# A change to a kernel

A Trainium2 kernel in Tile. Each change is traced through the code before it is run; then its result is given, and at the end why.

## The inputs

From the reference program:

~~~python
D_MODEL = 1024
BATCH = 1
SEQ = 2048
DEPTH = 1
CHUNK = 64
SSD_HEADS = 16
SSD_HEAD_DIM = 64
SSD_INNER = SSD_HEADS * SSD_HEAD_DIM
SSD_GROUPS = 2
SSD_STATE = 128
SSD_CONV = 4
SSD_SCAN_CHUNK = CHUNK
CONV_DIM = SSD_INNER + 2 * SSD_GROUPS * SSD_STATE
SB_HEADS = 16
SB_HEAD_DIM = 64
SB_INNER = SB_HEADS * SB_HEAD_DIM
SB_BLOCK = 128
N_BRANCH = 2
IN_SIZES = (SSD_INNER, CONV_DIM, SSD_HEADS, SB_INNER, SB_INNER, SB_INNER, SB_INNER, N_BRANCH * D_MODEL)
IN_COLS = sum(IN_SIZES)
EPS = 1e-6
kernel_name = "hybrid_ssd_stickbreaking_gated_block"
_drawn_inputs = setup_inputs
def setup_inputs(seed: int = 0) -> dict:
    key = jax.random.key(seed)
    ks = jax.random.split(key, 16)
    f32 = jnp.float32
    x = jax.random.normal(ks[0], (BATCH, SEQ, D_MODEL), f32)
    norm_pre = 1.0 + 0.05 * jax.random.normal(ks[1], (DEPTH, D_MODEL), f32)
    w_in = jax.random.normal(ks[2], (DEPTH, D_MODEL, IN_COLS), f32) * D_MODEL ** -0.5
    b_gate = 0.02 * jax.random.normal(ks[3], (DEPTH, N_BRANCH * D_MODEL), f32)
    conv_w = jax.random.normal(ks[4], (DEPTH, SSD_CONV, CONV_DIM), f32) * SSD_CONV ** -0.5
    conv_b = 0.02 * jax.random.normal(ks[5], (DEPTH, CONV_DIM), f32)
    u = jax.random.uniform(ks[6], (DEPTH, SSD_HEADS), f32)
    dt0 = jnp.exp(u * (math.log(0.1) - math.log(0.001)) + math.log(0.001))
    dt_bias = dt0 + jnp.log(-jnp.expm1(-dt0))
    a_log = jnp.log(jax.random.uniform(ks[7], (DEPTH, SSD_HEADS), f32, 1.0, 16.0))
    d_skip = 1.0 + 0.05 * jax.random.normal(ks[8], (DEPTH, SSD_HEADS), f32)
    ssd_norm = 1.0 + 0.05 * jax.random.normal(ks[9], (DEPTH, SSD_INNER), f32)
    w_ssd_proj = jax.random.normal(ks[10], (DEPTH, SSD_INNER, D_MODEL), f32) * SSD_INNER ** -0.5
    w_sb_proj = jax.random.normal(ks[11], (DEPTH, SB_INNER, D_MODEL), f32) * SB_INNER ** -0.5
    w_out = jax.random.normal(ks[12], (DEPTH, D_MODEL, D_MODEL), f32) * D_MODEL ** -0.5
    norm_post = 1.0 + 0.05 * jax.random.normal(ks[13], (DEPTH, D_MODEL), f32)
    return {"x": x, "norm_pre": norm_pre, "w_in": w_in, "b_gate": b_gate,
            "conv_w": conv_w, "conv_b": conv_b, "dt_bias": dt_bias, "a_log": a_log,
            "d_skip": d_skip, "ssd_norm": ssd_norm, "w_ssd_proj": w_ssd_proj,
            "w_sb_proj": w_sb_proj, "w_out": w_out, "norm_post": norm_post}
def setup_inputs(seed=0):
    import zlib
    import numpy as np
    out = dict(_drawn_inputs(seed))
    spreads = {}
    factors = {'b_gate': 8.0, 'conv_b': 2.862, 'd_skip': 3.058}
    for name, (base, spread) in spreads.items():
        noise = np.random.default_rng([zlib.crc32(name.encode()), seed]).standard_normal(out[name].shape)
        drawn = base * np.exp(spread * noise) if base else spread * noise
        out[name] = __import__('jax').numpy.asarray(drawn.astype(out[name].dtype))
    for name, factor in factors.items():
        out[name] = (out[name] * factor).astype(out[name].dtype)
    return out
~~~

## The kernel

This version passes the check below.

~~~python
import heapq
from contextlib import ExitStack
import concourse.bass as bass
import concourse.tile as tile
from concourse import mybir
from concourse._compat import with_exitstack
from concourse.masks import make_identity
F32 = mybir.dt.float32
F32R = mybir.dt.float32r
BF16 = mybir.dt.bfloat16
I32 = mybir.dt.int32
AF = mybir.ActivationFunctionType
ALU = mybir.AluOpType
PSUM = bass.MemoryType.PSUM
DRAM = bass.MemoryType.DRAM
P = 128
D = 1024
KT = D // P
TB = 512
HEADS = 16
HD = 64
EPS = 1e-6
WARM = 24
FW = (0.8, 0.9, 1.0, 1.0, 1.1, 1.2)
COL_Z = 0
COL_X = 1024
COL_B = 2048
COL_C = 2304
COL_DT = 2560
COL_Q = 2576
COL_K = 3600
COL_V = 4624
COL_ZSB = 5648
COL_G = 6672
ROW_NP = 0
ROW_BG = 8
ROW_CW = 24
ROW_CB = 72
ROW_SN = 84
NROW = 92
@with_exitstack
def hybrid_kernel(ctx, tc, x, norm_pre, w_in, b_gate, conv_w, conv_b, dt_bias, a_log, d_skip,
                  ssd_norm, w_ssd_proj, w_sb_proj, w_out, norm_post, out, dbg=None):
    nc = tc.nc
    L = x.shape[1]
    NTB = L // TB
    NCH = L // P
    CPB = TB // P
    x, w_in, out = x[0], w_in[0], out[0]
    w_ssd, w_sb, w_o = w_ssd_proj[0], w_sb_proj[0], w_out[0]
    last_pe = [None]
    def chain(i):
        if last_pe[0] is not None:
            tc.add_manual_dep(
                i.ins, last_pe[0].ins.name,
                mybir.DependencyInfo(mybir.DependencyClass.NoSync, mybir.DependencyReason.DATA),
                reason="order of the tensor engine")
        last_pe[0] = i
    def matmul(*a, **k):
        chain(nc.tensor.matmul(*a, **k))
    def transpose(*a):
        chain(nc.tensor.transpose(*a))
    def opened(*a, **k):
        cm = tc.tile_pool(*a, **k)
        return cm.__enter__(), lambda: cm.__exit__(None, None, None)
    cst = ctx.enter_context(tc.tile_pool(name="cst", bufs=1))
    drp = ctx.enter_context(tc.tile_pool(name="drp", bufs=1, space=DRAM))
    pp, close_pp = opened(name="pp", bufs=2, space=PSUM)
    ident = cst.tile([P, P], F32, name="ident")
    make_identity(nc, ident)
    tri = cst.tile([P, P], F32, name="tri")
    nc.gpsimd.memset(tri, 1.0)
    nc.gpsimd.affine_select(out=tri, in_=tri, compare_op=ALU.is_ge, fill=0.0, base=0,
                            pattern=[[1, P]], channel_multiplier=-1)
    ones = cst.tile([P, P], F32, name="ones")
    nc.vector.memset(ones, 1.0)
    pv = cst.tile([P, NROW], F32, name="pv")
    dsk = cst.tile([P, HEADS // 2], F32, name="dsk")
    def newton_rsqrt(v, y, t):
        nc.vector.tensor_single_scalar(t.bitcast(I32), v.bitcast(I32), 1, op=ALU.logical_shift_right)
        nc.vector.tensor_scalar(y.bitcast(I32), t.bitcast(I32), -1.0, 1597463007.0,
                                op0=ALU.mult, op1=ALU.add)
        for _ in range(3):
            nc.vector.tensor_mul(t, y, y)
            nc.vector.scalar_tensor_tensor(t, t, -0.5, v, op0=ALU.mult, op1=ALU.mult)
            nc.vector.scalar_tensor_tensor(y, t, 1.5, y, op0=ALU.add, op1=ALU.mult)
    kst = [drp.tile([P, L], F32, name=f"kst{h}") for h in range(HEADS)]
    qst = [drp.tile([P, L], F32, name=f"qst{h}") for h in range(HEADS)]
    vst = [drp.tile([L, 4, P], F32, name=f"vst{i}") for i in range(HEADS // 4)]
    csd = drp.tile([HEADS, L], F32, name="csd")
    ytd = [drp.tile([D, TB], F32, name=f"ytd{t}") for t in range(NTB)]
    otd = [drp.tile([D, TB], F32, name=f"otd{t}") for t in range(NTB)]
    zsd = [drp.tile([D, TB], F32, name=f"zsd{t}") for t in range(NTB)]
    gtd = [drp.tile([2 * D, TB], F32, name=f"gtd{t}") for t in range(NTB)]
    hp, close_hp = opened(name="hp", bufs=8)
    def big(dtype, name):
        return hp.tile([P, KT, TB], dtype, name=name, tag="h", bufs=8)
    hh, hl = [], []
    KH = KT // 2
    def prep_w(pool, bufs, src, col0, eng=None):
        hi, lo = [], []
        for half in range(2):
            raw = pool.tile([P, KH, P], F32, name="wraw", tag="wraw", bufs=2)
            nc.sync.dma_start(
                raw, src[half * KH * P:(half + 1) * KH * P, col0:col0 + P].rearrange("(k p) c -> p k c", p=P))
            h = pool.tile([P, KH, P], F32R, name="whi", tag="whi", bufs=bufs)
            nc.scalar.copy(h, raw)
            l = pool.tile([P, KH, P], F32R, name="wlo", tag="wlo", bufs=bufs)
            (eng or nc.vector).tensor_tensor(l, raw, h.bitcast(F32), op=ALU.subtract)
            hi.append(h)
            lo.append(l)
        return hi, lo
    def product(ps, w, sh, sl):
        hi, lo = w
        for k in range(KT):
            wh, wl = hi[k // KH][:, k % KH, :], lo[k // KH][:, k % KH, :]
            matmul(ps, wh, sh[:, k, :], start=(k == 0), stop=False)
            yield
            matmul(ps, wh, sl[:, k, :], start=False, stop=False)
            yield
            matmul(ps, wl, sh[:, k, :], start=False, stop=(k == KT - 1))
            yield
    def proj(w, tb, done):
        ps = pp.tile([P, TB], F32, name="proj", tag="pp")
        yield from product(ps, w, hh[tb], hl[tb])
        done(ps)
    clock = [0, 0]
    events = []
    def later(delay, fn):
        clock[1] += 1
        heapq.heappush(events, (clock[0] + delay, clock[1], fn))
    def run(gen):
        for _ in gen:
            clock[0] += 1
            while events and events[0][0] <= clock[0]:
                heapq.heappop(events)[2]()
    def flush():
        while events:
            heapq.heappop(events)[2]()
    def stage_qk(i, tb, hlt):
        c0 = COL_DT + i * P
        r = max(0, COL_Q - c0)
        while r < P:
            ch = c0 + r - COL_Q
            dst, ch = (qst, ch) if ch < D else (kst, ch - D)
            head, d0 = ch // HD, ch % HD
            n = min(HD - d0, P - r)
            dr = dst[head].rearrange("(s d) t -> d s t", s=2)
            nc.sync.dma_start(dr[d0:d0 + n, :, tb * TB:(tb + 1) * TB], hlt[r:r + n].bitcast(F32))
            r += n
    def done_qk(pool, i, tb, nb=2):
        def done(ps):
            hlt = pool.tile([P, 2, TB], F32R, name="hlt", tag="hlt", bufs=nb)
            nc.scalar.copy(hlt[:, 0, :], ps)
            nc.vector.tensor_sub(hlt[:, 1, :], ps, hlt[:, 0, :].bitcast(F32))
            stage_qk(i, tb, hlt)
        return done
    def done_z(j, tb):
        def done(ps):
            z = gz.tile([P, TB], F32, name="zb", tag="gz", bufs=2)
            nc.scalar.activation(z, ps, AF.Sigmoid)
            nc.vector.tensor_mul(z, z, ps)
            nc.sync.dma_start(zsd[tb][j * P:(j + 1) * P, :], z)
        return done
    def done_g(j, tb):
        def done(ps):
            z = gz.tile([P, TB], F32, name="zb", tag="gz", bufs=2)
            nc.scalar.activation(z, ps, AF.Sigmoid, bias=pv[:, ROW_BG + j:ROW_BG + j + 1])
            nc.sync.dma_start(gtd[tb][j * P:(j + 1) * P, :], z)
        return done
    wa, close_wa = opened(name="wa", bufs=2)
    WA = 4
    gz, close_gz = opened(name="gz", bufs=2)
    def prep_a(col0, eng=None):
        return prep_w(wa, WA, w_in, col0, eng)
    scn, close_scn = opened(name="sc", bufs=1)
    dtn = scn.tile([P, HEADS, NCH], F32, name="dtn")
    csn = scn.tile([P, HEADS, NCH], F32, name="csn")
    dec = scn.tile([P, HEADS, NCH], F32, name="dec")
    el = scn.tile([P, HEADS, NCH], F32, name="el")
    ev, close_ev = opened(name="ev", bufs=2)
    with tc.tile_pool(name="p0", bufs=2) as p0, tc.tile_pool(name="p0p", bufs=1, space=PSUM) as p0p:
        def load_x(tb):
            ts = []
            for c in range(CPB):
                xt = p0.tile([P, D], F32, name="xt", tag="xt", bufs=8)
                nc.sync.dma_start(xt, x[(tb * CPB + c) * P:(tb * CPB + c + 1) * P, :])
                ts.append(xt)
            return ts
        nc.scalar.square(pv[:, 0:1], ones[:, 0:1])
        xs0 = load_x(0)
        pvr = p0.tile([NROW, P], F32, name="pvr", bufs=1)
        nc.scalar.dma_start(pvr[ROW_NP:ROW_NP + 8], norm_pre.rearrange("o (r c) -> (o r) c", c=P))
        nc.scalar.dma_start(pvr[ROW_BG:ROW_BG + 16], b_gate.rearrange("o (r c) -> (o r) c", c=P))
        nc.scalar.dma_start(pvr[ROW_CW:ROW_CW + 48], conv_w.rearrange("o i (r c) -> (o i r) c", c=P))
        nc.scalar.dma_start(pvr[ROW_CB:ROW_CB + 12], conv_b.rearrange("o (r c) -> (o r) c", c=P))
        nc.scalar.dma_start(pvr[ROW_SN:ROW_SN + 8], ssd_norm.rearrange("o (r c) -> (o r) c", c=P))
        warm = p0p.tile([P, TB], F32, name="warm", tag="xtp", bufs=3)
        for _ in range(WARM):
            matmul(warm[:, :P], ones, ones, start=True, stop=True)
        def per_head(t):
            return t.unsqueeze(2).to_broadcast([P, HEADS, NCH])
        dps = p0p.tile([P, NCH, HEADS], F32, name="dps", tag="dps", bufs=1)
        def done_dt(tb):
            stage = done_qk(ev, 0, tb)
            def done(ps):
                dtr = p0.tile([HEADS, TB], F32, name="dtr", tag="dtr", bufs=2)
                nc.vector.tensor_copy(dtr, ps[:HEADS])
                stage(ps)
                def tr():
                    for c in range(CPB):
                        transpose(dps[:, tb * CPB + c, :], dtr[:, c * P:(c + 1) * P], ident[:HEADS, :HEADS])
                later(12, tr)
            return done
        def normalize(xs):
            for c0 in range(0, CPB, 2):
                ss, v, r, t = (p0.tile([P, 2], F32, name=n, tag=n, bufs=4) for n in ("ss", "v", "r", "t"))
                for c in range(2):
                    sq = p0.tile([P, D], F32, name="sq", tag="sq", bufs=1)
                    nc.scalar.activation(sq, xs[c0 + c], AF.Square, accum_out=ss[:, c:c + 1])
                with tc.high_priority():
                    nc.vector.tensor_scalar(v, ss, 1.0 / D, EPS, op0=ALU.mult, op1=ALU.add)
                    newton_rsqrt(v, r, t)
                for c in range(2):
                    nc.vector.tensor_scalar_mul(xs[c0 + c], xs[c0 + c], r[:, c:c + 1])
        def turn(tb, xs, k):
            ps = p0p.tile([P, TB], F32, name="xtp", tag="xtp", bufs=3)
            for c in range(CPB):
                transpose(ps[:, c * P:(c + 1) * P], xs[c][:, k * P:(k + 1) * P], ident)
            g = pv[:, ROW_NP + k:ROW_NP + k + 1]
            nc.scalar.mul(hh[tb][:, k, :], ps, g)
            nc.vector.scalar_tensor_tensor(hl[tb][:, k, :], ps, g, hh[tb][:, k, :].bitcast(F32),
                                           op0=ALU.mult, op1=ALU.subtract)
        hh += [big(F32R, f"hh{tb}") for tb in range(NTB)]
        hl += [big(F32R, f"hl{tb}") for tb in range(NTB)]
        normalize(xs0)
        w0 = prep_a(COL_DT, nc.gpsimd)
        pvp = pp.tile([P, TB], F32, name="pvp", tag="pp")
        transpose(pvp[:, :NROW], pvr, ident[:NROW, :NROW])
        nc.vector.tensor_copy(pv, pvp[:, :NROW])
        dsk_r = p0.tile([P, HEADS], F32, name="dsk_r", bufs=1)
        nc.sync.dma_start(dsk_r, d_skip.to_broadcast([P, HEADS]))
        dsk_v = dsk_r.rearrange("p (j two) -> p j two", two=2)
        nc.vector.tensor_copy(dsk[0:HD], dsk_v[0:HD, :, 0])
        nc.vector.tensor_copy(dsk[HD:P], dsk_v[HD:P, :, 1])
        bias = p0.tile([P, HEADS], F32, name="bias", bufs=1)
        nc.sync.dma_start(bias, dt_bias.to_broadcast([P, HEADS]))
        arow = p0.tile([P, HEADS], F32, name="arow", bufs=1)
        nc.sync.dma_start(arow, a_log.to_broadcast([P, HEADS]))
        nc.scalar.activation(arow, arow, AF.Exp)
        nc.vector.tensor_scalar_mul(arow, arow, -1.0)
        for k in range(KT):
            turn(0, xs0, k)
        w1 = prep_a(COL_DT + P)
        for tb in range(NTB):
            if tb + 1 < NTB:
                xs = load_x(tb + 1)
                normalize(xs)
                for k in range(KT):
                    later(6 + 5 * k, lambda tb=tb, xs=xs, k=k: turn(tb + 1, xs, k))
            run(proj(w0, tb, done_dt(tb)))
            run(proj(w1, tb, done_qk(ev, 1, tb)))
        w8 = prep_a(COL_DT + 8 * P)
        def softplus():
            shp = [P, HEADS, NCH]
            def tmp(name):
                return p0.tile(shp, F32, name=name, tag=name, bufs=1)
            xr, e, z, z2, pl, adt = (tmp(n) for n in ("xr", "e", "z", "z2", "pl", "adt"))
            nc.vector.tensor_tensor(xr, dps.rearrange("p c h -> p h c"), per_head(bias), op=ALU.add)
            nc.vector.scalar_tensor_tensor(e, xr, -1.0, xr, op0=ALU.mult, op1=ALU.max)
            nc.scalar.activation(e, e, AF.Exp, scale=-1.0)
            nc.vector.tensor_scalar_add(z, e, 2.0)
            nc.vector.reciprocal(z, z)
            nc.vector.tensor_mul(z, z, e)
            nc.vector.tensor_mul(z2, z, z)
            nc.vector.tensor_scalar_mul(pl, z2, 1.0 / 19.0)
            for n in range(17, 1, -2):
                nc.vector.scalar_tensor_tensor(pl, pl, 1.0 / n, z2, op0=ALU.add, op1=ALU.mult)
            nc.vector.scalar_tensor_tensor(pl, pl, 1.0, z, op0=ALU.add, op1=ALU.mult)
            nc.vector.tensor_scalar_max(xr, xr, 0.0)
            nc.vector.scalar_tensor_tensor(dtn, pl, 2.0, xr, op0=ALU.mult, op1=ALU.add)
            nc.vector.tensor_tensor(adt, dtn, per_head(arow), op=ALU.mult)
            return adt
        HC = HEADS * NCH
        csf = csn.rearrange("p h c -> p (h c)")
        def cumulate(adt):
            adf = adt.rearrange("p h c -> p (h c)")
            csp = p0p.tile([P, HC], F32, name="csp", tag="csp", bufs=1)
            matmul(csp, tri, adf, start=True, stop=True)
            ttp = p0p.tile([P, HC], F32, name="ttp", tag="ttp", bufs=1)
            matmul(ttp, ones, adf, start=True, stop=True)
            nc.scalar.copy(csf, csp)
            nc.scalar.activation(el.rearrange("p h c -> p (h c)"), ttp, AF.Exp)
            df = dec.rearrange("p h c -> p (h c)")
            nc.vector.tensor_sub(df, ttp, csf)
            nc.scalar.activation(df, df, AF.Exp)
        def cumulated():
            csv = csd.rearrange("h (c t) -> (h c) t", t=P)
            for r0 in range(0, HC, P):
                n = min(P, HC - r0)
                tp = p0p.tile([P, P], F32, name="cstp", tag="xtp", bufs=3)
                transpose(tp[:n], csf[:, r0:r0 + n], ident)
                ct = p0.tile([P, P], F32, name="cst_t", tag="ct", bufs=2)
                nc.vector.tensor_copy(ct[:n], tp[:n])
                nc.sync.dma_start(csv[r0:r0 + n], ct[:n])
        def chain_dt():
            adt = softplus()
            later(36, lambda: cumulate(adt))
            later(50, cumulated)
        later(14, chain_dt)
        for tb in range(NTB):
            run(proj(w8, tb, done_qk(ev, 8, tb)))
            if tb == 0:
                w9 = prep_a(COL_DT + 9 * P)
        flush()
    VW = 256
    vch = [(COL_V - 16, 16 + VW)] + [(COL_V + i * VW, VW) for i in range(1, 4)]
    with tc.tile_pool(name="va", bufs=2) as va, tc.tile_pool(name="vp", bufs=2, space=PSUM) as vp:
        kn = va.tile([P, NCH, 16], F32, name="kn", bufs=1)
        def prep_v(i):
            c0, cw = vch[i]
            vh, vl = [], []
            for k in range(KT):
                raw = va.tile([P, cw], F32, name="vraw", tag="vraw", bufs=4)
                nc.sync.dma_start(raw, w_in[k * P:(k + 1) * P, c0:c0 + cw])
                h = va.tile([P, cw], F32R, name="vhi", tag="vhi", bufs=12)
                nc.scalar.copy(h, raw)
                l = va.tile([P, cw], F32R, name="vlo", tag="vlo", bufs=12)
                nc.vector.tensor_sub(l, raw, h.bitcast(F32))
                vh.append(h)
                vl.append(l)
            return vh, vl
        def unit_v(i, c, wv):
            c0, cw = vch[i]
            vh, vl = wv
            off = cw - VW
            tb, o = c // CPB, (c % CPB) * P
            ps = vp.tile([P, TB], F32, name="vps", tag="vps", bufs=3)
            for k in range(KT):
                xh, xl = hh[tb][:, k, o:o + P], hl[tb][:, k, o:o + P]
                matmul(ps[:, :cw], xh, vh[k], start=(k == 0), stop=False)
                yield
                matmul(ps[:, :cw], xh, vl[k], start=False, stop=False)
                yield
                matmul(ps[:, :cw], xl, vh[k], start=False, stop=(k == KT - 1))
                yield
            if off:
                nc.vector.tensor_copy(kn[:, c, :], ps[:, :16])
            v = va.tile([P, 4, 2, HD], F32R, name="vt", tag="vt", bufs=3)
            src = ps[:, off:cw].rearrange("p (h d) -> p h d", d=HD)
            nc.scalar.copy(v[:, :, 0, :], src)
            nc.vector.tensor_sub(v[:, :, 1, :], src, v[:, :, 0, :].bitcast(F32))
            nc.sync.dma_start(vst[i][c * P:(c + 1) * P], v.bitcast(F32).rearrange("p h s d -> p h (s d)"))
        def last_k():
            knf = kn.rearrange("p c d -> p (c d)")
            kd = kst[HEADS - 1].rearrange("(s d) t -> d s t", s=2)
            for r0 in range(0, NCH * 16, P):
                n = min(P, NCH * 16 - r0)
                tp = vp.tile([P, P], F32, name="ktp", tag="ktp")
                transpose(tp[:n], knf[:, r0:r0 + n], ident)
                kt = va.tile([P, 2, P], F32R, name="kt", tag="kt")
                nc.scalar.copy(kt[:n, 0, :], tp[:n])
                nc.vector.tensor_sub(kt[:n, 1, :], tp[:n], kt[:n, 0, :].bitcast(F32))
                for c in range(n // 16):
                    t0 = (r0 // 16 + c) * P
                    nc.sync.dma_start(kd[HD - 16:HD, :, t0:t0 + P], kt[c * 16:(c + 1) * 16].bitcast(F32))
        wv = prep_v(0)
        for tb in range(NTB):
            run(proj(w9, tb, done_qk(ev, 9, tb)))
        for i in range(len(vch)):
            for c in range(NCH):
                if c == max(0, NCH - 6) and i + 1 < len(vch):
                    nxt = prep_v(i + 1)
                run(unit_v(i, c, wv))
            if i == 0:
                later(20, last_k)
            if i + 1 < len(vch):
                wv = nxt
        wb = prep_a(COL_B)
        flush()
    close_ev()
    sa, close_sa = opened(name="sa", bufs=1)
    sp, close_sp = opened(name="sp", bufs=1, space=PSUM)
    def chunked(t):
        return t.rearrange("p (c q) -> p c q", q=P)
    halo = {}
    def conv(ps, tb, ct, tag, bufs):
        xp = sa.tile([P, TB + 4], F32, name="xp", tag="xp", bufs=2)
        nc.scalar.copy(xp[:, 3:TB + 3], ps)
        if tb == 0:
            nc.vector.memset(xp[:, 0:3], 0.0)
        else:
            nc.vector.tensor_copy(xp[:, 0:3], halo[ct][:, TB:TB + 3])
        halo[ct] = xp
        acc = sa.tile([P, TB], F32, name="acc", tag="acc", bufs=1)
        nc.vector.tensor_scalar_mul(acc, xp[:, 0:TB], pv[:, ROW_CW + ct:ROW_CW + ct + 1])
        for i in range(1, 4):
            col = ROW_CW + 12 * i + ct
            nc.vector.scalar_tensor_tensor(acc, xp[:, i:i + TB], pv[:, col:col + 1], acc,
                                           op0=ALU.mult, op1=ALU.add)
        cb = pv[:, ROW_CB + ct:ROW_CB + ct + 1]
        o = sa.tile([P, TB], F32, name=tag, tag=tag, bufs=bufs)
        nc.scalar.activation(o, acc, AF.Sigmoid, bias=cb)
        nc.vector.scalar_tensor_tensor(o, acc, cb, o, op0=ALU.add, op1=ALU.mult)
        return o
    ZB = 3
    state = {}
    def tr4(dst, src):
        for c in range(CPB):
            transpose(dst[:, c * P:(c + 1) * P], src[:, c * P:(c + 1) * P], ident)
    def ssd(j, tb, xT, z, bn, sc, cT):
        hs = slice(2 * j, 2 * j + 2)
        cs = slice(tb * CPB, (tb + 1) * CPB)
        box = {}
        def tok(t):
            return t[:, hs, cs].rearrange("p h c -> p c h").unsqueeze(3).to_broadcast([P, CPB, 2, HD])
        def heads(t):
            return t.rearrange("p (c h d) -> p c h d", h=2, d=HD)
        def natural():
            ps = sp.tile([P, TB], F32, name="xnp", tag="tr", bufs=2)
            tr4(ps, xT)
            xd = box["xd"] = sa.tile([P, TB], F32, name="xd", tag="xd", bufs=2)
            nc.vector.tensor_tensor(heads(xd), heads(ps), tok(dtn), op=ALU.mult)
            xe = box["xe"] = sa.tile([P, TB], F32, name="xe", tag="xe", bufs=1)
            nc.gpsimd.tensor_tensor(heads(xe), heads(xd), tok(dec), op=ALU.mult)
        def decays():
            box["at"], box["ce"] = [], []
            for h in range(2):
                hd = 2 * j + h
                cb = sa.tile([P, TB], F32, name="csb", tag="csb", bufs=2)
                nc.sync.dma_start(cb, csd[hd:hd + 1, tb * TB:(tb + 1) * TB].to_broadcast([P, TB]))
                dl = sa.tile([P, TB], F32, name="dl", tag="dl", bufs=2)
                for c in range(CPB):
                    nc.vector.tensor_scalar(dl[:, c * P:(c + 1) * P], cb[:, c * P:(c + 1) * P],
                                            csn[:, hd, tb * CPB + c:tb * CPB + c + 1], 0.0,
                                            op0=ALU.subtract, op1=ALU.min)
                nc.scalar.activation(dl, dl, AF.Exp)
                nc.vector.tensor_mul(dl, dl, sc[tb])
                nc.scalar.activation(cb, cb, AF.Exp)
                nc.vector.tensor_mul(cb, cb, cT[tb])
                box["at"].append(dl)
                box["ce"].append(cb)
        def states():
            xe = box["xe"]
            stp = sp.tile([P, TB], F32, name="stp", tag="st", bufs=2)
            for c in range(CPB):
                matmul(stp[:, c * P:(c + 1) * P], bn[tb][:, c * P:(c + 1) * P],
                       xe[:, c * P:(c + 1) * P], start=True, stop=True)
            S = box["S"] = sa.tile([P, CPB + 1, P], F32, name="S", tag="S", bufs=2)
            if tb == 0:
                nc.vector.memset(S[:, 0, :], 0.0)
            else:
                nc.vector.tensor_copy(S[:, 0, :], state[j][:, CPB, :])
            for c in range(CPB):
                for h in range(2):
                    d = slice(h * HD, (h + 1) * HD)
                    nc.vector.scalar_tensor_tensor(
                        S[:, c + 1, d], S[:, c, d], el[:, 2 * j + h, tb * CPB + c:tb * CPB + c + 1],
                        stp[:, c * P + h * HD:c * P + (h + 1) * HD], op0=ALU.mult, op1=ALU.add)
            state[j] = S
        def output(c0, c1):
            if c0 == 0:
                box["yp"] = sp.tile([P, TB], F32, name="yp", tag="y", bufs=2)
            yp, xd, S = box["yp"], box["xd"], box["S"]
            for c in range(c0, c1):
                cols = slice(c * P, (c + 1) * P)
                for step in range(2):
                    for h in range(2):
                        dst = yp[h * HD:(h + 1) * HD, cols]
                        xc = slice(c * P + h * HD, c * P + (h + 1) * HD)
                        if step == 0:
                            matmul(dst, xd[:, xc], box["at"][h][:, cols], start=True, stop=False)
                        else:
                            matmul(dst, S[:, c, h * HD:(h + 1) * HD], box["ce"][h][:, cols],
                                   start=False, stop=True)
            if c1 == CPB:
                nc.vector.scalar_tensor_tensor(xT, xT, dsk[:, j:j + 1], yp, op0=ALU.mult, op1=ALU.add)
                nc.vector.tensor_mul(z, z, xT)
                nc.sync.dma_start(ytd[tb][j * P:(j + 1) * P, :], z)
        later(38, natural)
        later(24, decays)
        later(57, states)
        later(86, lambda: output(0, CPB))
    for g in range(2):
        bT, bn, sc, cT = [], [], [], []
        wc = prep_a(COL_C + g * P)
        def done_b(tb):
            def done(ps):
                b = conv(ps, tb, 8 + g, "bT", NTB)
                bT.append(b)
                def nat():
                    pt = sp.tile([P, TB], F32, name="bnp", tag="tr", bufs=2)
                    tr4(pt, b)
                    n = sa.tile([P, TB], F32, name="bn", tag="bn", bufs=NTB)
                    nc.scalar.copy(n, pt)
                    bn.append(n)
                later(40, nat)
            return done
        def done_c(tb):
            def done(ps):
                cc = conv(ps, tb, 10 + g, "cT", NTB)
                cT.append(cc)
                def scores():
                    pt = sp.tile([P, TB], F32, name="scp", tag="tr", bufs=2)
                    b = bT[tb]
                    for c in range(CPB):
                        cols = slice(c * P, (c + 1) * P)
                        matmul(pt[:, cols], b[:, cols], cc[:, cols], start=True, stop=True)
                    nc.vector.tensor_tensor(chunked(b), chunked(pt), tri.unsqueeze(1).to_broadcast([P, CPB, P]),
                                            op=ALU.mult)
                    sc.append(b)
                later(40, scores)
            return done
        for tb in range(NTB):
            run(proj(wb, tb, done_b(tb)))
        for tb in range(NTB):
            if tb == NTB - 1:
                wz = prep_a(COL_Z + 4 * g * P)
            run(proj(wc, tb, done_c(tb)))
        wx = prep_a(COL_X + 4 * g * P)
        for j in range(4 * g, 4 * g + 4):
            for tb in range(NTB):
                zt = []
                def done_zs(ps):
                    z = sa.tile([P, TB], F32, name="zs", tag="zs", bufs=ZB)
                    nc.scalar.activation(z, ps, AF.Sigmoid)
                    nc.vector.tensor_mul(z, z, ps)
                    zt.append(z)
                def done_x(ps):
                    xT = conv(ps, tb, j, "xT", 3)
                    ssd(j, tb, xT, zt[0], bn, sc, cT)
                run(proj(wz, tb, done_zs))
                if tb == NTB - 1:
                    if j % 4 < 3:
                        wz = prep_a(COL_Z + (j + 1) * P)
                    elif g == 0:
                        wb = prep_a(COL_B + P)
                    else:
                        wz = prep_a(COL_ZSB)
                run(proj(wx, tb, done_x))
                if tb == NTB - 1 and j % 4 < 3:
                    wx = prep_a(COL_X + (j + 1) * P)
    for tb in range(NTB):
        run(proj(wz, tb, done_z(0, tb)))
        if tb == 0:
            wg = prep_a(COL_G)
    flush()
    close_sp()
    close_sa()
    close_scn()
    ab, close_ab = opened(name="ab", bufs=1)
    ap, close_ap = opened(name="ap", bufs=1, space=PSUM)
    def tile_units(src, col0, done, last=False):
        w = prep_w(wa, WA, w_in, col0)
        for tb in range(NTB):
            yield from proj(w, tb, done(tb))
            if last and tb == 0:
                later(2, lambda: first_y(box_y))
    def fill_h():
        gate = 1
        for pr in range(HEADS // 2):
            if pr < 6:
                for i in (pr + 2, pr + 10):
                    yield from tile_units(w_in, COL_DT + i * P, lambda tb: done_qk(ab, i, tb, 1))
            if pr < 7:
                yield from tile_units(w_in, COL_ZSB + (pr + 1) * P,
                                      lambda tb: done_z(pr + 1, tb))
            ng = 2 if pr < 6 else (3 if pr == 6 else 16 - gate)
            for _ in range(ng):
                if gate < 16:
                    g = gate
                    gate += 1
                    yield from tile_units(w_in, COL_G + g * P, lambda tb: done_g(g, tb),
                                          last=(g == 15))
    rings = {}
    def ring(name, pieces):
        rings[name] = [pieces, 0]
    def piece(name):
        r = rings[name]
        r[1] += 1
        return r[0][r[1] % len(r[0])]
    def split(src, h, l, eng=None):
        nc.scalar.copy(h, src)
        (eng or nc.vector).tensor_tensor(l, src, h.bitcast(F32), op=ALU.subtract)
    def y_load(tb, g, rn, gap=0):
        raws = [piece(rn) for _ in range(4)]
        s0, s1, v, r = [piece(rn) for _ in range(4)]
        for k in range(4):
            nc.sync.dma_start(raws[k], ytd[tb][(4 * g + k) * P:(4 * g + k + 1) * P, :])
        def square(k, s0, s1):
            nc.scalar.square(s0, raws[k])
            if k:
                nc.gpsimd.tensor_tensor(s0, s0, s1, op=ALU.add)
        for k in range(4):
            if gap:
                later(gap * (k + 1), lambda k=k, s0=s0, s1=s1: square(k, s0, s1))
            else:
                square(k, s0, s1)
            s0, s1 = s1, s0
        return raws, s1, s0, v, r
    def y_norm(g, st, pool, tag, bufs):
        raws, acc, _, v, _ = st
        sps = pool.tile([P, TB], F32, name="sps", tag=tag, bufs=bufs)
        for c in range(CPB):
            matmul(sps[:, c:c + 1], acc[:, c * P:(c + 1) * P], ones[:, 0:1], start=True, stop=True)
        v, r, t = v[:, 0:CPB], v[:, CPB:2 * CPB], v[:, 2 * CPB:3 * CPB]
        nc.vector.tensor_scalar(v, sps[:, :CPB], 1.0 / 512, EPS, op0=ALU.mult, op1=ALU.add)
        with tc.high_priority():
            newton_rsqrt(v, r, t)
        def spread(gap=0, then=None):
            rb = pool.tile([P, TB], F32, name="rb", tag=tag, bufs=bufs)
            for c in range(CPB):
                matmul(rb[:, c * P:(c + 1) * P], r[:, c:c + 1].to_broadcast([P, P]), ident, start=True, stop=True)
            def scale(k):
                kt = 4 * g + k
                nc.vector.scalar_tensor_tensor(raws[k], raws[k], pv[:, ROW_SN + kt:ROW_SN + kt + 1], rb,
                                               op0=ALU.mult, op1=ALU.mult)
                if then is not None:
                    then(k)
            for k in range(4):
                if gap:
                    later(gap * (k + 1), lambda k=k: scale(k))
                else:
                    scale(k)
        return spread
    def y_split(g, st, yh, yl, eng=None):
        for k in range(4):
            split(st[0][k], yh[:, 4 * g + k, :], yl[:, 4 * g + k, :], eng)
    box_y = {}
    TBO = list(reversed(range(NTB)))
    def first_y(box):
        tb = TBO[0]
        scr = big(F32, "scr")
        mp = box["mp"] = big(F32, "mp")
        ring("a", [scr[:, i, :] for i in range(KT)])
        ring("o", [mp[:, i, :] for i in range(KT)])
        sts = [y_load(tb, 0, "a", 5), y_load(tb, 1, "o", 7)]
        def norms():
            yh, yl = big(F32R, "yh"), big(F32R, "yl")
            box["y"] = yh, yl
            def put(g, k):
                split(sts[g][0][k], yh[:, 4 * g + k, :], yl[:, 4 * g + k, :], nc.gpsimd)
            box["put"] = put
            box[0](4, lambda k: put(0, k))
        def norms1():
            box[1](4, lambda k: box["put"](1, k))
            later(17, lambda: ring("o", rings["a"][0]))
        def sums():
            for g in range(2):
                box[g] = y_norm(g, sts[g], pp, "pp", 2)
        later(36, sums)
        later(56, norms)
        later(70, norms1)
    def fill_y(box):
        tb, mp, y = TBO[0], box["mp"], box["y"]
        for dt in range(KT):
            w = prep_w(wa, WA, w_ssd, dt * P)
            ps = pp.tile([P, TB], F32, name="proj", tag="pp")
            yield from product(ps, w, *y)
            gt = piece("o")
            nc.sync.dma_start(gt, gtd[tb][dt * P:(dt + 1) * P, :])
            nc.vector.tensor_mul(mp[:, dt, :], gt, ps)
    n_main = 12 * 4 * 24 + 7 * 4 * 24 + 15 * 4 * 24
    n_main = n_main * NTB // 4
    steps = [(h, qs, kc) for h in range(HEADS) for qs in reversed(range(NTB)) for kc in reversed(range(qs + 1))]
    last_head = min(i for i, s in enumerate(steps) if s[0] == HEADS - 1)
    fills = {"gen": fill_h(), "left": n_main, "pos": 6 * last_head, "acc": 0.0, "late": False}
    def tick():
        clock[0] += 1
        while events and events[0][0] <= clock[0]:
            heapq.heappop(events)[2]()
    def fill(i):
        f = fills
        if f["pos"] <= 0:
            for _ in f["gen"]:
                tick()
            if f["late"]:
                return
            f.update(gen=fill_y(box_y), left=8 * 24, pos=6 * (len(steps) - last_head) - 3, acc=0.0, late=True)
        f["acc"] += f["left"] / f["pos"] * FW[i]
        f["pos"] -= 1
        while f["acc"] >= 1.0:
            f["acc"] -= 1.0
            f["left"] -= 1
            if next(f["gen"], 0) == 0:
                f["left"] = 0
                break
            tick()
    kts, vts, qts, pos, carry, ws = {}, {}, {}, {}, {}, {}
    def attn_load(s):
        if s >= len(steps):
            return
        h, qs, kc = steps[s]
        if (h, qs) not in qts:
            qa = ab.tile([P, TB], F32R, name="qa", tag="qa", bufs=2)
            qb = ab.tile([P, TB], F32R, name="qb", tag="qb", bufs=2)
            cols = slice(qs * TB, (qs + 1) * TB)
            nc.sync.dma_start(qa.bitcast(F32), qst[h][:, cols])
            nc.sync.dma_start(qb[0:HD].bitcast(F32), qst[h][HD:P, cols])
            nc.sync.dma_start(qb[HD:P].bitcast(F32), qst[h][0:HD, cols])
            qts[h, qs] = qa, qb
        if (h, kc) not in kts:
            k = ab.tile([P, TB], F32R, name="kt", tag="kt", bufs=4)
            nc.sync.dma_start(k.bitcast(F32), kst[h][:, kc * TB:(kc + 1) * TB])
            v = ab.tile([P, CPB, P], F32R, name="vt", tag="vt", bufs=4)
            nc.sync.dma_start(v.bitcast(F32), vst[h // 4][kc * TB:(kc + 1) * TB, h % 4, :].rearrange(
                "(c p) d -> p c d", p=P))
            kts[h, kc], vts[h, kc] = k, v
    def attn_qk(s, i):
        if s >= len(steps):
            return
        h, qs, kc = steps[s]
        diag = kc == qs
        W = (i + 1) * P if diag else TB
        qa, qb = qts[h, qs]
        k = kts[h, kc]
        qc = slice(i * P, (i + 1) * P)
        lg = ap.tile([P, TB], F32, name="lg", tag="lg", bufs=2)
        matmul(lg[:, :W], qa[:, qc], k[:, :W], start=True, stop=False)
        matmul(lg[:, :W], qb[:, qc], k[:, :W], start=False, stop=True)
        t = ab.tile([P, TB + 1], F32, name="tc", tag="tc", bufs=5)
        nc.gpsimd.memset(t[:, W:W + 1], 1.0)
        nc.scalar.activation(t[:, :W], lg[:, :W], AF.Sigmoid, scale=-0.125)
        w = ab.tile([P, TB], F32, name="sw", tag="sw", bufs=6)
        nc.scalar.activation(w[:, :W], lg[:, :W], AF.Sigmoid, scale=0.125)
        if diag:
            nc.gpsimd.affine_select(out=t[:, W - P:W], in_=t[:, W - P:W], compare_op=ALU.is_gt, fill=1.0, base=0,
                                    pattern=[[-1, P]], channel_multiplier=1)
            nc.gpsimd.affine_select(out=w[:, W - P:W], in_=w[:, W - P:W], compare_op=ALU.is_gt, fill=0.0, base=0,
                                    pattern=[[-1, P]], channel_multiplier=1)
        tr = t[:, W::-1]
        nc.vector.tensor_tensor_scan(tr, tr, tr, 1.0 if diag else carry[h, qs, i], ALU.mult, ALU.min)
        nc.vector.tensor_mul(w[:, :W], w[:, :W], t[:, 1:W + 1])
        if kc > 0:
            c = ab.tile([P, 1], F32, name="cy", tag="cy", bufs=8)
            nc.gpsimd.tensor_copy(c, t[:, 0:1])
            carry[h, qs, i] = c
        ws[s, i] = w
    wts = {}
    def attn_tr(s, kb):
        h, qs, kc = steps[s]
        q0 = kb if kc == qs else 0
        lo = q0 * P
        tp = ap.tile([P, TB], F32, name="wtp", tag="wtp", bufs=3)
        for i in range(q0, CPB):
            transpose(tp[:, i * P:(i + 1) * P], ws[s, i][:, kb * P:(kb + 1) * P], ident)
        wh = ab.tile([P, TB], F32R, name="wh", tag="wh", bufs=3)
        nc.scalar.copy(wh[:, lo:], tp[:, lo:])
        wl = ab.tile([P, TB], F32R, name="wl", tag="wl", bufs=3)
        nc.vector.tensor_sub(wl[:, lo:], tp[:, lo:], wh[:, lo:].bitcast(F32))
        wts[s, kb] = lo, wh, wl
    def attn_av(s, kb):
        h, qs, kc = steps[s]
        lo, wh, wl = wts.pop((s, kb))
        if (h, qs) not in pos:
            pos[h, qs] = ap.tile([P, TB], F32, name="po", tag="po", bufs=1)
        po, v = pos[h, qs], vts[h, kc]
        first = kc == qs and kb == 0
        final = kc == 0 and kb == CPB - 1
        matmul(po[:, lo:], v[:, kb, :], wh[:, lo:], start=first, stop=False, skip_group_check=True)
        matmul(po[:, lo:], v[:, kb, :], wl[:, lo:], start=False, stop=final, skip_group_check=True)
        if final:
            e0 = (h % 2) * HD
            mine, other = slice(e0, e0 + HD), slice(HD - e0, P - e0)
            z = ab.tile([P, TB], F32, name="zl", tag="zl", bufs=1)
            nc.sync.dma_start(z[mine], zsd[qs][h * HD:(h + 1) * HD, :])
            o = gz.tile([P, TB], F32, name="o", tag="gz", bufs=2)
            nc.scalar.copy(o[mine], po[other])
            nc.vector.tensor_add(o[mine], o[mine], po[mine])
            nc.vector.tensor_mul(o[mine], o[mine], z[mine])
            nc.sync.dma_start(otd[qs][h * HD:(h + 1) * HD, :], o[mine])
    attn_load(0)
    attn_load(1)
    for tb in range(NTB):
        if tb == NTB - 1:
            for i in range(CPB):
                later(1 + 6 * i, lambda i=i: attn_qk(0, i))
        run(proj(wg, tb, done_g(0, tb)))
    flush()
    for s in range(len(steps)):
        attn_load(s + 2)
        for i in range(CPB):
            attn_tr(s, i)
            attn_qk(s + 1, i)
            if i >= 2:
                attn_av(s, i - 2)
            fill(i)
        for i in range(2, CPB):
            attn_av(s, i)
            fill(i + 2)
    for _ in fills["gen"]:
        pass
    close_ap()
    close_ab()
    with tc.tile_pool(name="fc", bufs=1) as fc, tc.tile_pool(name="fp", bufs=1, space=PSUM) as fp:
        woh = [fc.tile([P, D], F32R, name=f"woh{k}") for k in range(KT)]
        wol = [fc.tile([P, D], F32R, name=f"wol{k}") for k in range(KT)]
        npb = []
        def load_wo(k):
            for n in range(2):
                ns = slice(n * TB, (n + 1) * TB)
                raw = piece("o")
                nc.sync.dma_start(raw, w_o[k * P:(k + 1) * P, ns])
                split(raw, woh[k][:, ns], wol[k][:, ns])
        def prep_o(tb):
            oh, ol = big(F32R, "oh"), big(F32R, "ol")
            for k in range(KT):
                o = piece("a")
                nc.sync.dma_start(o, otd[tb][k * P:(k + 1) * P, :])
                split(o, oh[:, k, :], ol[:, k, :])
            return oh, ol
        def combine(tb, dt, po, part, mh, ml):
            gt = piece("o")
            nc.sync.dma_start(gt, gtd[tb][D + dt * P:D + (dt + 1) * P, :])
            nc.vector.tensor_mul(gt, gt, po)
            nc.vector.tensor_add(gt, gt, part)
            split(gt, mh[:, dt, :], ml[:, dt, :])
        def out_unit(tb, c, n, mh, ml, pss, ss):
            ps = fp.tile([P, TB], F32, name="po", tag="po", bufs=5)
            ns = slice(n * TB, (n + 1) * TB)
            cs = slice(c * P, (c + 1) * P)
            for k in range(KT):
                matmul(ps, mh[:, k, cs], woh[k][:, ns], start=(k == 0), stop=False)
                yield
                matmul(ps, mh[:, k, cs], wol[k][:, ns], start=False, stop=False)
                yield
                matmul(ps, ml[:, k, cs], woh[k][:, ns], start=False, stop=(k == KT - 1))
                yield
            pss.append(ps)
            sq = piece("o")
            nc.scalar.activation(sq, ps, AF.Square, accum_out=ss[:, n:n + 1])
        def out_done(tb, c, pss, ss):
            r0 = (tb * CPB + c) * P
            v = fc.tile([P, 1], F32, name="v1", tag="v1", bufs=2)
            nc.vector.tensor_add(v, ss[:, 0:1], ss[:, 1:2])
            nc.vector.tensor_scalar(v, v, 1.0 / D, EPS, op0=ALU.mult, op1=ALU.add)
            r = fc.tile([P, 1], F32, name="r1", tag="r1", bufs=2)
            t = fc.tile([P, 1], F32, name="t1", tag="t1", bufs=2)
            newton_rsqrt(v, r, t)
            for n in range(2):
                ns = slice(n * TB, (n + 1) * TB)
                xt = piece("o")
                nc.sync.dma_start(xt, x[r0:r0 + P, ns])
                ot = piece("o")
                nc.vector.scalar_tensor_tensor(ot, pss[n], r, npb[n], op0=ALU.mult, op1=ALU.mult)
                (nc.vector if n else nc.gpsimd).tensor_tensor(ot, ot, xt, op=ALU.add)
                nc.sync.dma_start(out[r0:r0 + P, ns], ot)
        o_ops = prep_o(TBO[0])
        scr2 = big(F32, "scr2")
        npb = [scr2[:, n, :] for n in range(2)]
        for n in range(2):
            nc.sync.dma_start(npb[n], norm_post[:, n * TB:(n + 1) * TB].to_broadcast([P, TB]))
        ring("o", [scr2[:, i, :] for i in range(2, KT)])
        y_ops = None
        for it, tb in enumerate(TBO):
            nxt = TBO[it + 1] if it + 1 < NTB else None
            got = {}
            mh, ml = big(F32R, "mh"), big(F32R, "ml")
            for dt in range(KT):
                if it == 0:
                    part = box_y["mp"][:, dt, :]
                    load_wo(dt)
                else:
                    wy = prep_w(wa, WA, w_ssd, dt * P)
                    py = pp.tile([P, TB], F32, name="proj", tag="pp")
                    run(product(py, wy, *y_ops))
                    part = piece("o")
                    nc.sync.dma_start(part, gtd[tb][dt * P:(dt + 1) * P, :])
                    nc.vector.tensor_mul(part, part, py)
                wo = prep_w(wa, WA, w_sb, dt * P)
                po = pp.tile([P, TB], F32, name="proj", tag="pp")
                run(product(po, wo, *o_ops))
                combine(tb, dt, po, part, mh, ml)
                if dt == 3 and nxt is not None:
                    def load0():
                        got["g0"] = y_load(nxt, 0, "a")
                        def sum0():
                            later(28, y_norm(0, got["g0"], fp, "sq", 1))
                        later(44, sum0)
                    later(8, load0)
            if nxt is not None:
                def split0():
                    got["y"] = big(F32R, "yh"), big(F32R, "yl")
                    y_split(0, got["g0"], *got["y"])
                    got["g1"] = y_load(nxt, 1, "a")
                def norm1():
                    spread = y_norm(1, got["g1"], fp, "sq", 1)
                    def fin():
                        spread()
                        y_split(1, got["g1"], *got["y"])
                        got["o"] = prep_o(nxt)
                    later(28, fin)
                later(1, split0)
                later(60, norm1)
            for c in range(CPB):
                pss = []
                ss = fc.tile([P, 2], F32, name="ss", tag="ss", bufs=2)
                for n in range(2):
                    run(out_unit(tb, c, n, mh, ml, pss, ss))
                with tc.high_priority():
                    out_done(tb, c, pss, ss)
            if nxt is not None:
                flush()
                y_ops, o_ops = got["y"], got["o"]
    close_gz()
    close_wa()
    close_hp()
    close_pp()
    if dbg is not None:
        dbg(nc, dict(ytd=ytd, otd=otd, zsd=zsd, gtd=gtd, kst=kst, qst=qst, vst=vst, csd=csd))
_INS = ["x", "norm_pre", "w_in", "b_gate", "conv_w", "conv_b", "dt_bias", "a_log", "d_skip",
        "ssd_norm", "w_ssd_proj", "w_sb_proj", "w_out", "norm_post"]
def kernel(**inputs):
    import numpy as np
    import concourse.bacc as bacc
    from concourse.bass_utils import run_bass_kernel_spmd
    nc = bacc.Bacc("TRN2", target_bir_lowering=False, num_devices=1, dynamic_dma_scratch_size=1024)
    arrays, args = {}, []
    for name in _INS:
        a = np.ascontiguousarray(inputs[name])
        arrays[f"in_{name}"] = a
        args.append(nc.dram_tensor(f"in_{name}", a.shape, mybir.dt.from_np(a.dtype), kind="ExternalInput").ap())
    shape = inputs["x"].shape
    args.append(nc.dram_tensor("out", shape, F32, kind="ExternalOutput").ap())
    with tile.TileContext(nc) as tc:
        hybrid_kernel(tc, *args)
    r = run_bass_kernel_spmd(nc, [arrays], core_ids=[0])
    return r.results[0]["out"]
~~~

## The check

Each version is built for the chip and then run in the instruction-level simulator with its race detector on. The run must end, and the outputs must be finite and agree with the reference within bounds. A version can fail by a data race, a semaphore race, a deadlock, NaN or inf, wrong values, a read of memory that it has not written, or a refusal by the build. The simulator fills memory that was never written with NaN and refuses most reads of bytes that still belong to an earlier tile. Tile gives a tile its slot at its first write; tiles of one tag take their slots in the order in which the code first writes them, while other ready work may be reordered; a deadlock over slots is found when the kernel is built. The race detector takes semaphore waits and drains, with what follows from them, as order. Queue order serves between TensorE's matmuls and transposes, except in the row-tile case below; on another engine it does not order a compute instruction's write after an earlier compute instruction's read, whatever the distance. It also counts as data races, when nothing orders them, two engines on one PSUM bank and 32-partition quadrant, reads included; two matmuls from different row tiles of one tiling mode into one bank and quadrant; and two Pool instructions in which different Q7 cores both read or both write the same 16 partitions, the cores being counted from each operand's start partition. A wait on an engine's compute instruction covers its earlier compute instructions. Most reads of SBUF or PSUM bytes last written under another tensor's name are refused, padding included.

## Change 1, to the kernel above

~~~diff
--- before.py
+++ after.py
@@ -257,7 +257,7 @@
                 xs = load_x(tb + 1)
                 normalize(xs)
                 for k in range(KT):
-                    later(6 + 5 * k, lambda tb=tb, xs=xs, k=k: turn(tb + 1, xs, k))
+                    later((18 if tb == 0 else 8) + 4 * k, lambda tb=tb, xs=xs, k=k: turn(tb + 1, xs, k))
             run(proj(w0, tb, done_dt(tb)))
             run(proj(w1, tb, done_qk(ev, 1, tb)))
         w8 = prep_a(COL_DT + 8 * P)
@@ -479,7 +479,7 @@
                 nc.sync.dma_start(ytd[tb][j * P:(j + 1) * P, :], z)
         later(38, natural)
         later(24, decays)
-        later(57, states)
+        later(60, states)
         later(86, lambda: output(0, CPB))
     for g in range(2):
         bT, bn, sc, cT = [], [], [], []
@@ -648,9 +648,9 @@
         def sums():
             for g in range(2):
                 box[g] = y_norm(g, sts[g], pp, "pp", 2)
-        later(36, sums)
+        later(38, sums)
         later(56, norms)
-        later(70, norms1)
+        later(66, norms1)
     def fill_y(box):
         tb, mp, y = TBO[0], box["mp"], box["y"]
         for dt in range(KT):
~~~

### Trace

1. Hunks in order.
 - Hunk 1 moves `turn(tb + 1, xs, k)` from delay 6+5k to 18+4k (tb 0) or 8+4k. It touches PSUM tag `xtp` (3 slots), tiles `xt`, and `hh`/`hl` of the next block.
 - Hunk 2 moves `states` from 57 to 60. It touches `stp`, `S`, `xe`, `bn`.
 - Hunk 3 moves `sums` from 36 to 38 and `norms1` from 70 to 66. It touches `sps`/`rb` in `pp` (2 slots), `scr`, `mp`, `yh`, `yl` and ring "o".

2. Hunk 1: is every `turn` traced before its block is read? Each `tb` runs two products of 24 yields, so 48 ticks. For tb=0 the turns fire at 18, 22, ..., 46. For tb=1 and 2 they fire at 8, ..., 36. The next `run(proj(w0, tb+1, ...))` emits its first matmul at tick 48. The worst case, 46, is inside by two ticks.

3. Hunk 1, neighbours. `tr` is filed at 24 and fires at 36, writing `dps` in its own bank. `xtp` is in a pool separate from `pp`, so transposes between a product's matmuls leave its bank alone. `load_x` takes 4 of 8 `xt` slots. The previous four had their last readers traced in the preceding iteration, so no slot waits on a later load.

4. Hunk 2, with `ssd` filed at T and a period of 48: decays T+24, natural T+38, states T+60, output T+86. The next call's decays come at T+72 and its natural at T+86, after the older output by counter.
 - `states` needs `box["xe"]` from T+38. The next `xe` (one slot) comes at T+86.
 - `S` has two slots, and the output that read S(n-2) fired at T-10. `state[j]` for the same j was set at T+12.

5. Does 57 to 60 cross anything at the group change? After j=3, tb=3, `done_b(0)` runs at T+24 and its `nat` at T+64, which takes a `bn` slot. `states` at T+60 still precedes it, and reads old `bn[3]`, whose slot is asked for much later. After j=7 the four `done_z` products give 96 ticks, so output at 86 still runs, and `flush()` follows. No order between events changes, only matmul positions.

6. Hunk 3 timing. Let E be the end of product tb=0 of the last gate tile. `first_y` fires at E+2. Products 1, 2, 3 span E..E+24, E+24..E+48, E+48..E+72. The squares end at E+30. `sums` is now at E+40, inside product 2. `sps` g0 takes the slot product 1 leaves. `sps` g1 can follow once `tensor_scalar(v, sps...)` of g0 has read, a vector read that needs nothing later on PE.

7. `norms` is at E+58: `rb` g0 takes the slot beside product 3. Its scales are traced at E+62, 66, 70, 74. `norms1` is now at E+68, with product 3 four matmuls short of its end; previously it came at E+72, after the last one. Can `rb` g1 deadlock? Both slots are held, by product 3 (whose remaining matmuls are chained behind `rb` g1) and by `rb` g0. Only `rb` g0 can be released, and that needs the scales at E+70 and E+74, traced later.

8. Following those scales: `scalar_tensor_tensor(raws[k], raws[k], pv..., rb)` reads `scr` pieces, `pv` and `rb` g0. Between E+68 and E+74 the trace adds, among others, scale g0 k=2 and put(0,2), scale g1 k=0 on `mp`, put(1,0) on `yh`/`yl`, `done_g`, the start of `fill_y` and attention work; apart from scale g0 k=2 on its own piece, none writes `scr`. The scales therefore depend on no PE instruction after `rb` g1. They are ready work on VectorE, which may be scheduled ahead of items still waiting for PE. The slot frees, `rb` g1 writes, product 3 ends. It is a stall and not a cycle.

9. Is `box["put"]` or `box[1]` needed too early? They are set at E+58 and E+40, both before E+68. g1 puts come at E+72, 76, 80, 84. `fill_y` starts after E+72 and reads `yh[:, 4]` at E+84, and k=5, 6, 7 at 87, 90, 93, all later than the matching put. g0 puts (62..74) precede reads at 72, 75, 78, 81.

10. Ring switch: `later(17, ...)` fires at E+85, before the first `piece("o")` near E+96. By then g1's raws in `mp` have all been scaled and split, and `scr` is last used at E+74. The first `fill_y` tile takes product 3's slot after `done_g`.

11. No values, shapes, start flags or spaces change. The riskiest new access is `rb` g1 in `pp` inside product 3, closed by `rb` g0's scales depending only on `scr`, `pv` and `rb` g0. A residual risk is a slot deadlock found by the build. The forecast is a pass.

Verdict before the run: it passes the check (chance of passing: 85 in 100).

### Result

The version passed the check.

## Why change 1 passed

A near version read memory that it had not written, or went out of bounds:

~~~text
RuntimeError: Attempt to read data for sbuf tensor yh_28137 (id: 4331) accessed memory that's potentially conflicting with
  - hl1_199 (line 97, id: 25)
~~~

From that version to this one:

~~~diff
--- before.py
+++ after.py
@@ -649,7 +649,7 @@
             for g in range(2):
                 box[g] = y_norm(g, sts[g], pp, "pp", 2)
-        later(42, sums)
-        later(62, norms)
-        later(76, norms1)
+        later(38, sums)
+        later(56, norms)
+        later(66, norms1)
     def fill_y(box):
         tb, mp, y = TBO[0], box["mp"], box["y"]
~~~

The place most easily broken is the group 1 half of `yh` and `yl`. `fill_y` reads them through `product`, while `put(1, k)` is traced only by timed events. Let E be the end of the first of the last gate tile's four products; `first_y` fires at E+2.

With `later(66, norms1)`, `box[1](4, lambda k: box["put"](1, k))` runs at E+68 and the puts come at E+72, 76, 80, 84. The gate tile ends at E+72, so `fill_y` first reads k=4, 5, 6, 7 at E+84, 87, 90, 93. Every piece has its writer in the trace before its reader, and k=7 has nine ticks to spare.

In the near version `later(76, norms1)` puts them at E+82, 86, 90, 94. Only k=7 is late, by one tick. Its group 0 puts, at E+68, 72, 76, 80, still precede the reads at E+72, 75, 78, 81.

The message fits: a read of `yh_28137` met bytes still belonging to `hl1_199`, likely piece k=7, which the message does not name. The deciding rule comes from the code and that message: outside run-time loops, Tile by itself orders a read only after a write already traced.

On a chip. No chip run of this version is shown, and a pass in the simulator leaves that open.

The trace in hindsight. The forecast was right. Step 9 decided it: its puts at E+72, 76, 80, 84 and reads at E+84, 87, 90, 93 recount correctly, and the last of these pairs, piece k=7, is the one that the near version breaks. Step 11 ranks `rb` g1 as the riskiest access, whereas the near run shows the put-before-read order of `yh` as the edge; step 9 had closed it. Step 8 rested partly on VectorE work being scheduled ahead of waiting items. The pass settles that doubt for the build: no slot cycle arises from `rb` g1 inside product 3. It also settles the two-tick margin of `turn` in step 2.

To carry over. When a change retimes callbacks that write an operand piece by piece, list the tick of each write and of the first read of that same piece, down to the last piece, and require every write to be traced first.
